# A change to a kernel

A Trainium2 kernel in Tile. Each change is traced through the code before it is run; then its result is given, and at the end why.

## The inputs

From the reference program:

~~~python
D_MODEL = 1024
BATCH = 1
SEQ = 1024
DEPTH = 2
N_MIXERS = 2
N_ATTN_LAYERS = (DEPTH + 1) // 2
N_HGRN_LAYERS = DEPTH // 2
ATTN_HEAD_DIM = 64
ATTN_HEADS = D_MODEL // ATTN_HEAD_DIM
DILATED_PATTERNS = ((128, 1), (512, 4), (2048, 16))
N_GROUPS = len(DILATED_PATTERNS)
ROPE_THETA = 10000.0
HGRN_EXPAND = 128
HGRN_HEADS = D_MODEL // HGRN_EXPAND
HGRN_DK = HGRN_EXPAND
HGRN_DV = D_MODEL // HGRN_HEADS
HGRN_CHUNK = 64
D_FF = 4 * D_MODEL
LN_EPS = 1e-5
RMS_EPS = 1e-6
DEEPNORM_ALPHA = (2 * DEPTH) ** 0.25
DEEPNORM_BETA = (8 * DEPTH) ** -0.25
kernel_name = 'hybrid_dilated_attn_hgrn2_deepnorm'
F32 = jnp.float32
_drawn_inputs = setup_inputs
def setup_inputs(seed: int = 0) -> dict:
    key = jax.random.key(seed)
    ks = jax.random.split(key, 13)
    d_attn_in = N_GROUPS * 3 * ATTN_HEADS * ATTN_HEAD_DIM
    d_attn_out = ATTN_HEADS * ATTN_HEAD_DIM
    d_hgrn_in = 2 * HGRN_HEADS * HGRN_DK + HGRN_HEADS * HGRN_DV
    d_hgrn_out = HGRN_HEADS * HGRN_DV
    nrm = lambda k, shape, scale: jax.random.normal(k, shape, F32) * scale
    return {
        'x': nrm(ks[0], (BATCH, SEQ, D_MODEL), 1.0),
        'attn_w_in': nrm(ks[1], (N_ATTN_LAYERS, D_MODEL, d_attn_in), D_MODEL ** -0.5),
        'attn_w_out': nrm(ks[2], (N_ATTN_LAYERS, d_attn_out, D_MODEL), d_attn_out ** -0.5 * DEEPNORM_BETA),
        'hgrn_w_in': nrm(ks[3], (N_HGRN_LAYERS, D_MODEL, d_hgrn_in), D_MODEL ** -0.5),
        'hgrn_w_out': nrm(ks[4], (N_HGRN_LAYERS, d_hgrn_out, D_MODEL), d_hgrn_out ** -0.5 * DEEPNORM_BETA),
        'hgrn_norm_g': 1.0 + nrm(ks[5], (N_HGRN_LAYERS, d_hgrn_out), 0.02),
        'lb_logits': nrm(ks[6], (DEPTH, HGRN_HEADS * HGRN_DK), 0.1),
        'ln_mix_g': 1.0 + nrm(ks[7], (DEPTH, D_MODEL), 0.02),
        'ln_mix_b': nrm(ks[8], (DEPTH, D_MODEL), 0.02),
        'ln_ffn_g': 1.0 + nrm(ks[9], (DEPTH, D_MODEL), 0.02),
        'ln_ffn_b': nrm(ks[10], (DEPTH, D_MODEL), 0.02),
        'ffn_w_up': nrm(ks[11], (DEPTH, D_MODEL, D_FF), D_MODEL ** -0.5),
        'ffn_w_down': nrm(ks[12], (DEPTH, D_FF, D_MODEL), D_FF ** -0.5 * DEEPNORM_BETA),
    }
def setup_inputs(seed=0):
    import zlib
    import numpy as np
    out = dict(_drawn_inputs(seed))
    spreads = {}
    factors = {'hgrn_norm_g': 60.239, 'lb_logits': 8.0}
    for name, (base, spread) in spreads.items():
        noise = np.random.default_rng([zlib.crc32(name.encode()), seed]).standard_normal(out[name].shape)
        drawn = base * np.exp(spread * noise) if base else spread * noise
        out[name] = __import__('jax').numpy.asarray(drawn.astype(out[name].dtype))
    for name, factor in factors.items():
        out[name] = (out[name] * factor).astype(out[name].dtype)
    return out
~~~

## The kernel

This version passes the check below. Parts that the changes do not touch are left out, as marked.

~~~python
import math
from contextlib import ExitStack
import concourse.bass as bass
import concourse.tile as tile
from concourse import mybir
from concourse.masks import make_identity
from concourse._compat import with_exitstack
F32 = mybir.dt.float32
F32R = mybir.dt.float32r
U8 = mybir.dt.uint8
AF = mybir.ActivationFunctionType
ALU = mybir.AluOpType
AX = mybir.AxisListType
P = 128
D = 1024
S = 1024
NK = D // P
# ... lines 18 to 26 left out
RMS_EPS = 1e-6
CH = 64
NCH = S // CH
NSLOT = 50
# ... lines 31 to 41 stand in the diff
LOADDN = 8
SPLITDN = 2
SPLIT3 = 4
SHIFT = 4
# ... lines 46 to 57 left out
def trunk_kernel(
    ctx: ExitStack,
    tc: tile.TileContext,
    x: bass.AP,
    xT: bass.AP,
# ... lines 63 to 68 stand in the diff
    ln_mix_g: bass.AP,
    ln_mix_b: bass.AP,
    ln_ffn_g: bass.AP,
    ln_ffn_b: bass.AP,
    w_up: bass.AP,
    w_down: bass.AP,
    cos_t: bass.AP,
    sin_t: bass.AP,
    masks: bass.AP,
    cmask: bass.AP,
    smask: bass.AP,
    bsel: bass.AP,
    out: bass.AP,
):
    nc = tc.nc
    cp = ctx.enter_context(tc.tile_pool(name="cp", bufs=1))
# ... lines 85 to 87 left out
    ps = ctx.enter_context(tc.tile_pool(name="ps", bufs=1, space=bass.MemoryType.PSUM))
    dp = ctx.enter_context(tc.tile_pool(name="dp", bufs=1, space=bass.MemoryType.DRAM))
    def U(name, dt=F32):
        return up.tile([P, 1024], dt, name=name, tag="u")
    def bank(tag, name):
        return ps.tile([P, 512], F32, name=name, tag=tag, bufs={"mm": 3, "s": 2, "pt": 2, "o": 1}[tag])
    def small(shape, name, bufs=4, dt=F32):
        return sp.tile(shape, dt, name=name, tag=name, bufs=bufs)
    act = nc.scalar.activation
    class in_order:
        def __init__(self, engines):
            self.engines = engines
# ... lines 100 to 116 left out
    one = cp.tile([P, 1], F32, name="one")
    nc.gpsimd.memset(one, 1.0)
    def split(raw, hi, lo):
        act(hi, raw, AF.Copy)
        nc.vector.tensor_sub(lo, raw, hi.bitcast(F32))
    def w_load(ap, name):
        raw = U(name + "r")
        nc.sync.dma_start(raw, ap)
        hi = U(name + "h", F32R)
        lo = U(name + "l", F32R)
        split(raw, hi, lo)
        return hi, lo
    class XT:
        def __init__(self, name):
            self.hi = [U(name + "h", F32R) for _ in range(NK // 2)]
            self.lo = [U(name + "l", F32R) for _ in range(NK // 2)]
        def h(self, k, c=slice(0, 512)):
            return self.hi[k // 2][:, (k % 2) * 512 + c.start:(k % 2) * 512 + c.stop]
        def l(self, k, c=slice(0, 512)):
            return self.lo[k // 2][:, (k % 2) * 512 + c.start:(k % 2) * 512 + c.stop]
    def new_xT(half, name):
        return XT(name)
    def proj(w, xs):
        wh = w[0].rearrange("p (k c) -> p k c", c=P)
        wl = w[1].rearrange("p (k c) -> p k c", c=P)
        o = bank("mm", "pmm")
        for k in range(NK):
            nc.tensor.matmul(o, wh[:, k], xs.h(k), start=k == 0, stop=False)
            nc.tensor.matmul(o, wh[:, k], xs.l(k), start=False, stop=False)
            nc.tensor.matmul(o, wl[:, k], xs.h(k), start=False, stop=k == NK - 1)
        return o
    def rows(ps_t, a, w, t, dm, ks, start, stop):
        n = len(ks)
        for i, k in enumerate(ks):
            ah, al = a[k]
            wh, wl = w[k][:2]
# ... lines 153 to 160 left out
    def ln_math(z, gB, bB, store=None):
        st = small([P, 2, 6], "lnst")
# ... lines 163 to 180 left out
        act(z, z, AF.Copy, scale=w[:, 3:4])
        nc.gpsimd.tensor_add(z, z, bB)
    def z_tr(z):
        out_ = []
        for j in range(2):
            pt = bank("pt", "lnpt")
# ... lines 187 to 189 left out
            out_.append(pt)
        return out_
    def put(his, los, src, c, eng=None):
        src = src.rearrange("p (k c) -> p k c", c=P)
        for i in range(2):
            hi = his[i].rearrange("p (k c) -> p k c", c=512)[:, :, c]
            lo = los[i].rearrange("p (k c) -> p k c", c=512)[:, :, c]
            act(hi, src[:, 2 * i:2 * i + 2], AF.Copy)
            (eng or nc.vector).tensor_sub(lo, src[:, 2 * i:2 * i + 2], hi.bitcast(F32))
    def ln_tr(t, z, xs):
        x_ = xs[t // 4]
        c = slice((t % 4) * P, (t % 4) * P + P)
# ... lines 202 to 209 stand in the diff
                                 [U(f"{self.name}{n}l", F32R) for _ in range(2)])
            return self.parts[n]
        def h(self, n, k):
            return self.parts[n][0][k // 2][:, (k % 2) * 512:(k % 2) * 512 + 512]
        def l(self, n, k):
            return self.parts[n][1][k // 2][:, (k % 2) * 512:(k % 2) * 512 + 512]
# ... lines 216 to 219 left out
        def add(self, t, z):
            half, c = t // 4, slice((t % 4) * P, (t % 4) * P + P)
            first = not self.seen or self.seen[0] == half
            self.seen.append(half)
            v, g = nc.vector, nc.gpsimd
            p0, p1 = z_tr(z)
            def scratch(n):
                return wp.tile([P, 512], F32, name=f"fs{n}", tag="p" if n % 2 else "pts")
            def put_(n, src, eng=None):
                put(*self.tiles(n), src, c, eng)
            if half == 0:
# ... lines 231 to 236 stand in the diff
                act(self.keep(a, t), p0, AF.Copy)
                act(self.keep(b, t), p1, AF.Copy)
                return
            t1, t2, t3, t4 = (scratch(n) for n in (1, 2, 3, 4))
            if half == 1:
                w12 = scratch(0)
                act(w12, p0, AF.Copy)
                v.tensor_sub(t3, p1, w12)
                g.tensor_sub(t1, w12, self.keep("11", t))
                put_("T3", t3)
                v.tensor_sub(t2, p1, t1)
                put_("T1", t1)
                g.tensor_sub(t4, self.keep("21", t), t2)
            else:
                b22 = self.keep("22", t)
                v.tensor_sub(t1, self.keep("12", t), p0)
                g.tensor_sub(t3, b22, self.keep("12", t))
                g.tensor_sub(t2, b22, t1)
                put_("T1", t1)
                v.tensor_sub(t4, p1, t2)
                put_("T3", t3)
            put_("T2", t2)
            put_("T4", t4)
    def parts_of(src, name):
        t = U(name, F32R)
        split(src, t[:, 0:512], t[:, 512:1024])
        return t
    def attention(pre, hc):
# ... lines 265 to 274 left out
        L, R = slice(0, 512), slice(512, 1024)
# ... lines 276 to 286 left out
        def make_T(i):
# ... lines 288 to 295 left out
            src = {1: "11", 2: "21", 6: "T2", 7: "T3", 3: "22", 5: "T1", 4: "T4"}[i]
            src = xc.pop(src) if src == "T3" or src == "T4" else xc[src] if src in xc else xr[src]
# ... lines 298 to 326 left out
        raw, H = {}, {}
# ... lines 328 to 339 left out
        comb = {}
        def split_w_(n):
# ... lines 342 to 356 left out
            src = a[{2: 1, 1: 0, 7: 2, 4: 3}[i]] if i in (2, 1, 7, 4) else comb[gi, j][0 if i == 5 else 1]
# ... lines 358 to 393 left out
        def pieces(pr, g, qT, kT, vT, og, sS):
            st = {}
            def has_prev(b):
                return (g == 0 and b > 0) or (g == 1 and b % 2 == 1)
            def vtrans():
                vn = U("vn")
# ... lines 400 to 406 left out
            def qk(b0):
                sb = [bank("s", "s").rearrange("p (b k) -> p b k", b=2) for _ in range(2)]
                for j in range(2):
# ... lines 410 to 413 left out
                    for h in range(2):
                        nc.tensor.matmul(sb[h][:, j, :n], qT[h * HD:(h + 1) * HD, b * P:(b + 1) * P],
                                         kT[h * HD:(h + 1) * HD, k0:k0 + n], start=True, stop=True,
                                         skip_group_check=True)
# ... lines 418 to 543 left out
        oN = []
        fill = {}
        def at(slot, f):
            fill.setdefault(slot, []).append(f)
# ... lines 548 to 554 left out
        def product(n):
            gi, i, j = seq[n]
            begin, end = i in (2, 1, 5), i in (2, 4, 3)
# ... lines 558 to 561 left out
            for k in range(4):
                wh, wl = w[:, k * P:(k + 1) * P], w[:, 512 + k * P:512 + (k + 1) * P]
# ... lines 564 to 602 left out
        def unit_work(gi, a, base):
# ... lines 604 to 611 left out
            def begin():
# ... lines 613 to 622 left out
            if g == GORD[-1]:
                steps = combine(pr, ml[pr])
# ... lines 625 to 629 left out
        order = in_order((mybir.EngineType.PE, mybir.EngineType.DVE))
# ... lines 631 to 651 left out
        for n in range(len(seq)):
# ... lines 653 to 679 left out
            if n % 21 == 14:
                last = gi == len(groups) - 1
                base = n + 7
                work = [unit_work(gi, a, base) for a in range(2)]
                for a in range(2):
                    adds, rope_of, core, stats, mix = work[a]
                    steps = [f for t in range(2) for f in (lambda rope_of=rope_of, t=t: rope_of(t),
                                                           lambda adds=adds, t=t: adds[t][0](),
                                                           lambda adds=adds, t=t: adds[t][1]())]
                    if last:
                        both = [lambda f=f: (f[0](), f[1]()) for f in (steps[1:3], steps[4:6])]
# ... lines 691 to 707 left out
        (ra, ca, sa, _), (rb, cb, sb_, mx) = tail
# ... lines 709 to 714 left out
    class Out:
        def __init__(self, w_dram, name, mixer):
            self.w_dram, self.name, self.mixer = w_dram, name, mixer
            self.w, self.raw, self.xo = {}, {}, [None, None]
# ... lines 719 to 722 left out
        def pre_steps(self, oN):
# ... lines 724 to 728 left out
            def steps():
# ... lines 730 to 745 left out
        def load(self, k, oN, h):
            if k >= SPILL[self.mixer]:
                self.raw[k] = oN[k]
                return
            self.raw[k] = U("onr")
            c = slice(h * 512, h * 512 + 512)
            nc.sync.dma_start(self.raw[k][:, c], oN[k][:, c])
# ... lines 753 to 756 left out
        def pre(self, oN):
            for k in range(NPRE):
                self.load(k, oN, 0)
                self.load_w(k)
            for k in range(NPRE):
                self.split_k(k, 0)
    def outproj_ln(pr, oN, fill, resid, gB_ap, bB_ap, keep):
# ... lines 764 to 779 left out
        def load_z(t):
            while len(z) <= min(t, 7):
                zt = U("z")
                nc.sync.dma_start(zt, resid(len(z)))
                z.append(zt)
        load_z(2)
        parts = {}
        total = max(len(fill), 1)
        count = [0, 0]
        ticks = 3 * nka + 5 * 7
        def tick():
            count[0] += 1
            while fill and count[1] * ticks < count[0] * total:
                for f in fill.pop(0):
                    f()
                count[1] += 1
        def stage_a(tiles, ks):
            os = [bank("mm", "pmm") for _ in tiles]
            for k in ks:
                for (t, dm), o in zip(tiles, os):
                    rows(o, a, w, t, dm, (k,), k == ks[0], k == ks[-1])
                    tick()
            for (t, dm), o in zip(tiles, os):
                c = slice(dm * 512, dm * 512 + 512)
# ... lines 804 to 812 stand in the diff
        ks = list(range(nka))
        stage_a([(0, 0), (1, 0), (2, 0)], ks)
        for n, (t, dm) in enumerate([(0, 1), (1, 1), (2, 1), (3, 0), (3, 1)]):
            load_z(max(t, 1) + 1)
            if n in (1, 3) and len(w) < NK:
                k = len(w)
# ... lines 819 to 825 stand in the diff
            stage_a([(t, dm)], ks)
            if n >= EARLY[pr.mixer]:
                second(2)
        while len(w) < NK:
# ... lines 830 to 832 left out
        while fill:
            for f in fill.pop(0):
                f()
        for k in range(len(ks), NK):
            pr.raw[k] = oN[k]
# ... lines 838 to 840 left out
        second(NK)
        xn = Fast(name + "f")
        def tr(t):
            xn.add(t, z[t])
# ... lines 845 to 873 left out
        late = []
# ... lines 875 to 877 left out
    def ffn(li, xf, late, res, gB_ap, bB_ap, last, pre=None):
        hd = hds[li]
        SRC = ("A11", "A12", "S4", "A22", "S1", "S2", "S3")
        NB = ("11", "21", "22", "T4", "T1", "T2", "T3")
        NP = NFF // 2
        v, g = nc.vector, nc.gpsimd
        L, R = slice(0, 512), slice(512, 1024)
# ... lines 885 to 887 left out
        raw, comb, H = {}, {}, {}
        st = [{} for _ in range(NP)]
# ... lines 890 to 904 left out
        def split_up(n):
# ... lines 906 to 908 left out
            wa = raw[key(p, 0, i)]
# ... lines 910 to 913 left out
            wb = raw[key(p, 1, i)]
# ... lines 915 to 932 left out
        def low_up():
            while lows:
                t, src = lows.pop(0)
# ... lines 936 to 955 left out
        def product_up(n):
            p, i = seq[n]
            o, w, b = acc(p, i), H.pop((p, i)), NB[i - 1]
            begin, end = i in (1, 6, 5, 4), i in (2, 7, 4, 3)
            for k in range(4):
                wh, wl = w[:, k * P:(k + 1) * P], w[:, 512 + k * P:512 + (k + 1) * P]
# ... lines 962 to 981 left out
                    v.tensor_add(c22, st[p]["C"], u3)
# ... lines 983 to 1003 left out
        ORD = (1, 6, 7, 5, 4, 2)
        PASS = ((0, 1), (2,), (3,))
        steps = [(i, j, (0, 1, 2, 3)) for i in ORD for j in range(NP)]
# ... lines 1007 to 1012 left out
        def load_down(n):
            if n >= len(steps):
                return
            i, j, qs = steps[n]
# ... lines 1017 to 1055 left out
        def split_step(n):
            i, j, qs = steps[n]
# ... lines 1058 to 1086 left out
        cur = {}
        def product_down(n):
            i, j, qs = steps[n]
# ... lines 1090 to 1092 left out
            if j == 0 and i in (6, 2):
                cur["y"] = [bank(t, "pdy") for t in ("s", "s", "pt", "pt")]
            o = cur["y" if i in (6, 7, 4, 2) else "x"]
            begin, end = j == 0 and i in (1, 5, 6, 2), j == NP - 1 and i in (1, 2, 3, 4)
            for n_, q in enumerate(qs):
                h, l = sh[:, n_ * P:(n_ + 1) * P], sl[:, n_ * P:(n_ + 1) * P]
                nc.tensor.matmul(o[q], h, T_[:, L], start=begin, stop=False, skip_group_check=True)
                if n not in begun:
                    begun[n] = list(nc.cur_bb.bb.instructions)[-1].name
                nc.tensor.matmul(o[q], h, T_[:, R], start=False, stop=False, skip_group_check=True)
                nc.tensor.matmul(o[q], l, T_[:, L], start=False, stop=end, skip_group_check=True)
        z, sb, norm, todo = {}, {}, {}, []
# ... lines 1105 to 1109 left out
            for t in range(q0, q0 + 4):
                z[t] = U("z")
                nc.sync.dma_start(z[t], res[t * P:(t + 1) * P, :])
        def mix(t, c, other):
# ... lines 1114 to 1134 stand in the diff
            if j == 8 and i == 7:
                residual(4)
            if j == 8 and i == 5:
                residual(0)
# ... lines 1139 to 1141 left out
            if j == NP - 1:
                if i == 1:
                    for q in range(4):
                        act(piece("p1", q), x_[q], AF.Copy)
                elif i == 6:
                    for q in range(4):
                        v.tensor_add(piece("u2", q), y_[q], piece("p1", q))
                elif i == 7:
                    for q in range(4):
                        v.tensor_add(piece("u3", q), y_[q], piece("p1", q))
                        todo.append(lambda q=q: mix(4 + q, L, piece("p1", q)))
                        todo.append(lambda q=q: mix(4 + q, R, piece("u3", q)))
                elif i == 5:
                    for q in range(4):
                        todo.append(lambda q=q: plus(4 + q, R, x_[q]))
                        todo.append(lambda q=q: mix(q, L, piece("p1", q)))
                        todo.append(lambda q=q: mix(q, R, piece("u2", q)))
                elif i == 4:
                    for q in range(4):
                        plus(4 + q, L, y_[q])
                        todo.extend([None, lambda q=q: norm_of(4 + q), None])
                elif i == 2:
                    for q in range(4):
                        plus(q, L, y_[q])
                    if not last:
                        for q in (4, 5):
                            todo.extend([None, None, lambda q=q: tr(q), None, None])
                        todo.extend([None] * 7)
                    else:
                        todo.extend([None] * 17)
                elif qs == PASS[0]:
# ... lines 1173 to 1194 stand in the diff
                    f()
        for n in range(LOADUP):
            load_up(n)
        for n in range(SPLITUP):
            split_up(n)
        low_up()
        order = in_order((mybir.EngineType.PE, mybir.EngineType.DVE, mybir.EngineType.SP, ))
        for n in range(len(seq)):
            if n == 2 * NAHEAD:
                order.__enter__()
# ... lines 1205 to 1208 left out
            f = late.pop(0) if late else None
# ... lines 1210 to 1218 left out
        order.__exit__()
        order = in_order(())
        order.__enter__()
        for n in range(len(steps)):
            load_down(n + LOADDN)
            product_down(n)
            split_down(n + SPLITDN)
            if n + SPLIT3 < len(steps) and len(steps[n + SPLIT3][2]) == 1:
                split_down(n + SPLITDN + 1)
# ... lines 1228 to 1234 stand in the diff
        cc = {}
        def c8(name):
            cc[name] = cp.tile([P, 8], F32, name="hc_" + name)
            return cc[name]
# ... lines 1239 to 1244 left out
        act(e, e, AF.Exp)
# ... lines 1246 to 1254 left out
        v.tensor_scalar(oml, lb, -1.0, 1.0, op0=ALU.mult, op1=ALU.add)
# ... lines 1256 to 1266 left out
        A = safe_ln(lb, "A")
        cut(A, lb, "Am")
        C = safe_ln(oml, "C")
        dd = c8("dd")
        v.tensor_scalar(dd, oml, -1.0, 1.0, op0=ALU.mult, op1=ALU.add)
# ... lines 1272 to 1276 left out
        v.tensor_mul(C, C, dd)
        v.tensor_mul(iz, iz, lb)
        v.tensor_sub(C, C, iz)
        cut(C, oml, "Cm")
        CA = c8("CA")
        v.tensor_sub(CA, C, A)
        g = cp.tile([P, 8], F32, name="hg")
        nc.sync.dma_start(g, hgrn_g)
        cm = cp.tile([P, 512], U8, name="cm")
        cmf = wp.tile([P, 512], F32, name="cmf", tag="p")
# ... lines 1287 to 1310 stand in the diff
                    pt = bank("pt", "hpt")
                    for i in range(4):
                        b = j * 4 + i
                        nc.tensor.transpose(pt[:, i * P:(i + 1) * P], src[:, b * P:(b + 1) * P], ident)
                    act(d[:, j * 512:(j + 1) * 512], pt, AF.Copy)
                st[name] = d
            def amat(j):
                s = bank("s", "as")
                for i in range(4):
                    t = j * 4 + i
                    nc.tensor.matmul(s[:, i * P:(i + 1) * P], kd[:, t * P:(t + 1) * P], qd[:, t * P:(t + 1) * P],
                                     start=True, stop=True, skip_group_check=True)
                nc.vector.copy_predicated(aTs[j], cm, s)
            def kv(j):
                if j == 0:
                    st["S"] = [U("stA"), U("stB")]
                kb = [bank("s" if j else "pt", "kvps") for _ in range(2)]
                cs = [c for c in range(j * 8, j * 8 + 8) if c < NCH - 1]
                for c in cs:
                    r = slice((c % 2) * CH, (c % 2) * CH + CH)
                    t = c // 2
                    nc.tensor.matmul(kb[c % 2][:, (t % 4) * P:(t % 4 + 1) * P], st["k2n"][r, t * P:(t + 1) * P],
                                     st["vn"][r, t * P:(t + 1) * P], start=True, stop=True, skip_group_check=True)
                for c in cs:
                    dst = state(c + 1)
                    kvc = kb[c % 2][:, (c // 2 % 4) * P:(c // 2 % 4 + 1) * P]
                    if c == 0:
                        nc.vector.tensor_copy(dst, kvc)
                    else:
                        nc.vector.scalar_tensor_tensor(dst, state(c), dec[:, c:c + 1], kvc,
                                                       op0=ALU.mult, op1=ALU.add)
            def state(c):
                return st["S"][c // 8][:, (c % 8) * P:(c % 8 + 1) * P]
            def omat(j):
                o = bank("o" if j == 0 else "s", "ho")
                for i in range(4):
                    t = j * 4 + i
                    cs = slice(i * P, (i + 1) * P)
                    nc.tensor.matmul(o[:, cs], aTs[j][:, cs], st["vn"][:, t * P:(t + 1) * P],
                                     start=True, stop=False, skip_group_check=True)
                    for c in (2 * t, 2 * t + 1):
                        if c == 0:
                            continue
                        nc.tensor.matmul(o[(c % 2) * CH:(c % 2) * CH + CH, cs], qd[:, c * CH:(c + 1) * CH],
                                         state(c), start=False, stop=c % 2 == 1, skip_group_check=True)
                sq = wp.tile([P, 512], F32, name="sq", tag="p")
                act(sq, o, AF.Square)
                w = small([P, 4, 4], "rms")
                nc.vector.tensor_reduce(w[:, 0], sq.rearrange("p (t e) -> p t e", e=P), axis=AX.X, op=ALU.add)
                nc.vector.tensor_scalar(w[:, 0], w[:, 0], 1.0 / P, RMS_EPS, op0=ALU.mult, op1=ALU.add)
                act(w[:, 1], w[:, 0], AF.Ln)
                act(w[:, 1], w[:, 1], AF.Exp, scale=-0.5)
                nc.vector.tensor_mul(w[:, 2], w[:, 0], w[:, 1])
                nc.vector.tensor_mul(w[:, 2], w[:, 2], w[:, 1])
                nc.vector.tensor_scalar(w[:, 2], w[:, 2], -0.5, 1.5, op0=ALU.mult, op1=ALU.add)
                nc.vector.tensor_mul(w[:, 3], w[:, 2], w[:, 1])
                on = wp.tile([P, 512], F32, name="on", tag="pts")
                nc.vector.tensor_mul(on.rearrange("p (t e) -> p t e", e=P), o.rearrange("p (t e) -> p t e", e=P),
                                     w[:, 3].unsqueeze(2).broadcast_to([P, 4, P]))
# ... lines 1370 to 1463 stand in the diff
    x3d = dp.tile([S, D], F32, name="x3d")
    x5d = dp.tile([S, D], F32, name="x5d")
    pr = Out(w_attn_out, "a", 0)
    hc = []
    oN, fill = attention(pr.pre_steps, hc)
# ... lines 1469 to 1478 stand in the diff
def _constants():
    import numpy as np
    f = np.float32
    half = HD // 2
# ... lines 1483 to 1494 left out
    cm = ((kj >= qi) & (kj // CH == qi // CH)).astype(f)
    cmask = np.tile(cm, (1, 4))
    sm = np.ones((P, S), f)
    sm[:, ::CH] = 0.0
# ... lines 1499 to 1501 left out
    return {"cos_t": cos_t, "sin_t": sin_t, "masks": masks, "cmask": cmask, "smask": sm, "bsel": bsel}
def _arrays(inputs):
    import numpy as np
    i = {k: np.asarray(v) for k, v in inputs.items()}
    def cols(w):
        n = w.shape[-1] // P
        return w.reshape(NK, P, n, P).transpose(2, 1, 0, 3).reshape(n, P, NK * P)
    x = i["x"][0]
    xt = x.T.reshape(NK, P, 2, 512).transpose(2, 1, 0, 3).reshape(2, P, NK * 512)
    arr = {
        "x": x,
# ... lines 1513 to 1519 stand in the diff
        "ln_mix_g": i["ln_mix_g"],
        "ln_mix_b": i["ln_mix_b"],
        "ln_ffn_g": i["ln_ffn_g"],
        "ln_ffn_b": i["ln_ffn_b"],
        "w_up": np.stack([cols(i["ffn_w_up"][l]) for l in range(2)]),
        "w_down": i["ffn_w_down"].reshape(2, NFF, P, D),
    }
    arr.update(_constants())
    return {k: np.ascontiguousarray(v) for k, v in arr.items()}
def kernel(**inputs):
# ... lines 1530 to 1535 left out
    arrays = {f"in_{k}_dram": v for k, v in _arrays(inputs).items()}
    args = [nc.dram_tensor(k, v.shape, _mybir.dt.from_np(v.dtype), kind="ExternalInput").ap()
            for k, v in arrays.items()]
    o = nc.dram_tensor("out_0_dram", (S, D), F32, kind="ExternalOutput").ap()
# ... lines 1540 to 1543 left out
~~~

## The check

Each version is built for the chip and then run in the instruction-level simulator with its race detector on. The run must end, and the outputs must be finite and agree with the reference within bounds. A version can fail by a data race, a semaphore race, a deadlock, NaN or inf, wrong values, a read of memory that it has not written, or a refusal by the build. The simulator fills memory that was never written with NaN and refuses most reads of bytes that still belong to an earlier tile. Tile gives a tile its slot at its first write; tiles of one tag take their slots in the order in which the code first writes them, while other ready work may be reordered; a deadlock over slots is found when the kernel is built. The race detector takes semaphore waits and drains, with what follows from them, as order. Queue order serves between TensorE's matmuls and transposes, except in the row-tile case below; on another engine it does not order a compute instruction's write after an earlier compute instruction's read, whatever the distance. It also counts as data races, when nothing orders them, two engines on one PSUM bank and 32-partition quadrant, reads included; two matmuls from different row tiles of one tiling mode into one bank and quadrant; and two Pool instructions in which different Q7 cores both read or both write the same 16 partitions, the cores being counted from each operand's start partition. A wait on an engine's compute instruction covers its earlier compute instructions. Most reads of SBUF or PSUM bytes last written under another tensor's name are refused, padding included.

## Change 1, to the kernel above

~~~diff
--- before.py
+++ after.py
@@ -31,11 +31,15 @@
 NPRE = 2
 PREA = 3
 SPILL = (6, 5)
-NKA = (6, 7)
+NKA = (6, 6)
 EARLY = (2, 0)
 NAHEAD = 8
 NSTAY = 4
 LATE = 2
+LATEH = 2
+LOADH = 5
+SPLITH = 3
+LAG = 6
 LOADUP = 6
 SPLITUP = 3
 HOLD = 5
@@ -63,6 +67,7 @@
     w_attn: bass.AP,
     w_attn_out: bass.AP,
     w_hgrn: bass.AP,
+    w_hgrn_v: bass.AP,
     w_hgrn_out: bass.AP,
     hgrn_g: bass.AP,
     lb_logits: bass.AP,
@@ -202,8 +207,8 @@
         for j, pt in enumerate(z_tr(z)):
             put(x_.hi[2 * j:2 * j + 2], x_.lo[2 * j:2 * j + 2], pt, c)
     class Fast:
-        def __init__(self, name):
-            self.name, self.parts, self.raw, self.seen = name, {}, {}, []
+        def __init__(self, name, all4=False):
+            self.name, self.all4, self.parts, self.raw, self.seen = name, all4, {}, {}, []
         def tiles(self, n):
             if n not in self.parts:
                 self.parts[n] = ([U(f"{self.name}{n}h", F32R) for _ in range(2)],
@@ -231,6 +236,8 @@
                 put_("11", p0)
                 put_("21", p1)
             else:
+                if self.all4:
+                    put_("12", p0)
                 put_("22", p1)
             if first:
                 a, b = ("11", "21") if half == 0 else ("12", "22")
@@ -804,9 +811,11 @@
                 nc.vector.scalar_tensor_tensor(z[t][:, c], z[t][:, c], ALPHA, o, op0=ALU.mult, op1=ALU.add)
                 parts[t, dm] = ks
         ahead = [k for k in range(NK)]
+        def ready(k):
+            return len(oN) > k and oN[k] is not None
         def second(n):
             for _ in range(n):
-                if ahead and len(oN) > ahead[0]:
+                if ahead and ready(ahead[0]):
                     k = ahead.pop(0)
                     pr.load(k, oN, 1)
                     split_k(k, 1)
@@ -819,7 +828,7 @@
                 pr.load_w(k)
                 pr.split_w(k, 1)
             k = len(ks)
-            if k < 7 and len(oN) > k and k < len(w):
+            if k < 7 and ready(k) and k < len(w):
                 pr.raw[k] = oN[k]
                 split_k(k, 0)
                 ks = ks + [k]
@@ -1114,21 +1123,16 @@
             v.scalar_tensor_tensor(z[t][:, c], z[t][:, c], ALPHA, other, op0=ALU.mult, op1=ALU.add)
         def plus(t, c, o):
             v.tensor_add(z[t][:, c], o, z[t][:, c])
-        xn = [None, None]
+        xn = None if last else Fast(f"f{li}n", True)
         def tr(t):
-            if xn[t // 4] is None:
-                xn[t // 4] = new_xT(t // 4, f"f{li}n")
-            ln_tr(t, z[t], xn)
+            xn.add(t ^ 4, z[t])
         def norm_of(t):
             if last:
                 ln_math(z[t], norm["g"], norm["b"], out[t * P:(t + 1) * P, :])
                 return
             ln_math(z[t], norm["g"], norm["b"])
             nc.sync.dma_start(x3d[t * P:(t + 1) * P, :], z[t])
-        def finish(t):
-            norm_of(t)
-            if not last:
-                tr(t)
+        step = lambda: next(pre, None)
         def after(n):
             i, j, qs = steps[n]
             x_, y_ = cur.get("x"), cur.get("y")
@@ -1173,22 +1177,22 @@
                     for q in qs:
                         plus(q, R, x_[q])
                     if last:
-                        todo.extend([None, lambda: finish(0), None, None, None, None, lambda: finish(1), None])
+                        todo.extend([None, lambda: norm_of(0), None, None, None, None, lambda: norm_of(1), None])
                     else:
-                        todo.extend([None, lambda: tr(6), None, lambda: finish(0), None, None, None,
-                                     lambda: tr(7), None, lambda: finish(1), None, None, None])
+                        todo.extend([None, lambda: tr(6), step, lambda: norm_of(0), step, step, step,
+                                     lambda: tr(7), step, lambda: norm_of(1), step, step, step])
                 elif qs == PASS[1]:
                     plus(qs[0], R, x_[qs[0]])
-                    todo.extend([None, lambda: finish(2)])
-                    if pre:
-                        todo.append(pre)
+                    todo.extend([None, lambda: norm_of(2)])
+                    if not last:
+                        todo.extend([None, step, None, step])
                 else:
                     plus(qs[0], R, x_[qs[0]])
                     while todo:
                         f = todo.pop(0)
                         if f:
                             f()
-                    finish(qs[0])
+                    norm_of(qs[0])
             elif todo:
                 f = todo.pop(0)
                 if f:
@@ -1228,7 +1232,13 @@
                 split_down(n + SPLIT3)
             after(n)
         order.__exit__()
-        return xn, []
+        late = []
+        if not last:
+            for _ in pre:
+                pass
+            for t in range(4):
+                late += [lambda t=t: tr(t)] + [None] * LATEH
+        return xn, late
     def hgrn_consts():
         lg = cp.tile([P, 2, 8], F32, name="lg")
         nc.sync.dma_start(lg, lb_logits)
@@ -1287,24 +1297,69 @@
         nc.sync.dma_start(cmf, cmask)
         v.tensor_copy(cm, cmf)
         return A, C, CA, g, cm
-    class GateW:
+    class HgrnW:
         def __init__(self):
-            self.order = [(hd, t) for hd in range(8) for t in (1, 0, 2)]
-            self.loaded = {}
-        def prefetch(self, i):
-            if i < len(self.order) and i not in self.loaded:
-                hd, t = self.order[i]
-                self.loaded[i] = w_load(w_hgrn[t * 8 + hd], "w")
-    def hgrn(xs, late, consts, pre, gw):
+            self.raw, self.H, self.comb = {}, {}, {}
+        def load_v(self, ch, k2):
+            t = self.raw[ch, k2] = U("wvr")
+            nc.sync.dma_start(t.rearrange("p (k c) -> p k c", c=512),
+                              w_hgrn_v[2 * k2:2 * k2 + 2, :, ch * 512:ch * 512 + 512].rearrange("k p c -> p k c"))
+        def split_v(self, ch, k):
+            r = (k % 2) * 512
+            self.H[ch, k] = parts_of(self.raw[ch, k // 2][:, r:r + 512], "wv")
+        def v_steps(self, ch):
+            for n in range(10):
+                if n % 2 == 0 and n < 8:
+                    self.load_v(ch, n // 2)
+                if n >= 2:
+                    self.split_v(ch, n - 2)
+                yield
+        def load(self, i, p):
+            f, q = w_hgrn[8 + p], w_hgrn[p]
+            if i == 2:
+                t = self.raw["A", p] = U("wa")
+                nc.sync.dma_start(t, f)
+            elif i == 5:
+                t = self.raw["B", p] = U("wb")
+                nc.sync.dma_start(t, q)
+        def split(self, i, p):
+            L, R = slice(0, 512), slice(512, 1024)
+            v = nc.vector
+            a, b = self.raw["A", p], self.raw.get(("B", p))
+            if i == 5:
+                t = self.comb[p] = U("wc")
+                v.tensor_add(t[:, L], b[:, L], b[:, R])
+                v.tensor_sub(t[:, R], t[:, L], a[:, L])
+                src = t[:, L]
+            elif i == 1:
+                src = a[:, L]
+            elif i == 2:
+                src = a[:, R]
+            elif i == 6:
+                src = self.comb[p][:, R]
+            elif i == 3:
+                src = self.comb[p][:, L]
+                v.tensor_sub(src, a[:, R], self.comb[p][:, R])
+            elif i == 7:
+                src = b[:, L]
+                v.tensor_sub(src, a[:, L], src)
+            else:
+                src = b[:, R]
+            self.H[i, p] = parts_of(src, "H")
+    def hgrn(xf, late, consts, pre, hw):
         A, C, CA, gT, cm = consts
+        v = nc.vector
+        L, R = slice(0, 512), slice(512, 1024)
         aTt = U("aT")
         nc.gpsimd.memset(aTt, 0.0)
         aTs = [aTt[:, 0:512], aTt[:, 512:1024]]
         sm = U("smask")
         nc.sync.dma_start(sm, smask)
-        order, loaded, prefetch = gw.order, gw.loaded, gw.prefetch
-        def head_pieces(hd, kd, kd2, qd, vT, dec, oNt):
+        def head_pieces(hd, kd, kd2, qd, dec, oN):
             st = {}
+            def values():
+                st["vn"] = U("vn")
+                nc.sync.dma_start(st["vn"].rearrange("p (t c) -> p t c", c=P), vd[hd])
             def trans(src, name):
                 d = U(name)
                 for j in range(2):
@@ -1370,94 +1425,156 @@
                 st["on", j] = on
             def otr(j):
                 on = st.pop(("on", j))
+                if j == 0:
+                    st["oN"] = U("oN")
+                oNt = st["oN"]
                 pt = bank("pt", "opt")
                 for i in range(4):
                     nc.tensor.transpose(pt[:, i * P:(i + 1) * P], on[:, i * P:(i + 1) * P], ident)
                 act(oNt[:, j * 512:(j + 1) * 512], pt, AF.Identity, scale=gT[:, hd:hd + 1])
-                if hd < SPILL[1] and j == 1:
-                    nc.sync.dma_start(ond[1, hd], oNt)
-            return [
-                [lambda: trans(vT, "vn"), lambda: amat(0), lambda: amat(1), lambda: trans(kd2, "k2n")],
-                [lambda: kv(0)],
-                [lambda: kv(1), lambda: omat(0)],
-                [lambda: omat(1)],
-                [],
-                [lambda: otr(0), lambda: otr(1)],
-            ]
+                if j == 1:
+                    if hd < SPILL[1]:
+                        nc.sync.dma_start(ond[1, hd], oNt)
+                    oN[hd] = ond[1, hd] if hd < SPILL[1] else oNt
+            return {
+                2: [values],
+                LAG: [lambda: amat(0), lambda: amat(1)],
+                LAG + 1: [lambda: trans(kd2, "k2n")],
+                LAG + 2: [lambda: kv(0)],
+                LAG + 3: [lambda: kv(1)],
+                LAG + 4: [lambda: omat(0)],
+                LAG + 5: [lambda: omat(1)],
+                LAG + 6: [lambda: otr(0), lambda: otr(1)],
+            }
+        def gates_f(p, z, cur):
+            a1 = U("a1")
+            act(a1, z, AF.Abs)
+            act(a1, a1, AF.Exp, scale=-1.0)
+            act(a1, a1, AF.Ln, bias=one)
+            ls = U("ls")
+            v.scalar_tensor_tensor(ls, z, 0.0, a1, op0=ALU.min, op1=ALU.subtract)
+            v.scalar_tensor_tensor(z, z, 0.0, a1, op0=ALU.max, op1=ALU.add)
+            act(a1, ls, AF.Abs, bias=CA[:, p:p + 1])
+            act(a1, a1, AF.Exp, scale=-1.0)
+            act(a1, a1, AF.Ln, bias=one)
+            v.tensor_scalar(ls, ls, C[:, p:p + 1], A[:, p:p + 1], op0=ALU.add, op1=ALU.max)
+            v.tensor_add(ls, ls, a1)
+            v.tensor_tensor_scan(a1, sm, ls, 0.0, op0=ALU.mult, op1=ALU.add)
+            b = a1
+            bl = b.rearrange("p (c i) -> p c i", i=CH)[:, :, CH - 1:CH]
+            v.tensor_add(z, z, b)
+            act(ls, z, AF.Exp, bias=C[:, p:p + 1], scale=-1.0)
+            zv = z.rearrange("p (c i) -> p c i", i=CH)
+            v.tensor_tensor(zv, bl.broadcast_to([P, NCH, CH]), zv, op=ALU.subtract)
+            act(z, z, AF.Exp, bias=C[:, p:p + 1])
+            dec = small([P, NCH], "dec", 3)
+            act(dec, bl.rearrange("p c i -> p (c i)"), AF.Exp)
+            cur.update(kd=ls, kd2=z, dec=dec, b=b)
+        def gates_q(p, q, cur):
+            a3 = U("a3")
+            act(a3, q, AF.Abs)
+            act(a3, a3, AF.Exp, scale=-1.0)
+            act(a3, a3, AF.Ln, bias=one)
+            v.scalar_tensor_tensor(a3, q, 0.0, a3, op0=ALU.min, op1=ALU.subtract)
+            v.tensor_add(a3, a3, cur["b"])
+            act(a3, a3, AF.Exp)
+            v.tensor_mul(q, q, a3)
+            cur["qd"] = q
         oN = []
-        pend = []
-        prefetch(0)
-        n = 0
-        for hd in range(8):
-            e = {}
-            slots = [(t, h) for t in (1, 0, 2) for h in range(2)]
-            if hd == 0:
-                slots = [(1, 1), (0, 1), (2, 1), (1, 0), (0, 0), (2, 0)]
-                for i in range(3):
-                    prefetch(i)
-            seen = set()
-            cur = {}
-            for t, h in slots:
-                bi = hd * 3 + (1, 0, 2).index(t)
-                prefetch(bi)
-                prefetch(bi + 1)
-                if t not in e:
-                    e[t] = U(("qe", "ze", "vTh")[t])
-                if bi == len(order) - 1 and h == 1 and hd:
-                    pre(oN)
-                o = proj(loaded[bi], xs[h])
-                act(e[t][:, h * 512:(h + 1) * 512], o, AF.Copy)
-                both = (t, 1 - h) in seen
-                seen.add((t, h))
-                if pend:
-                    for f in pend.pop(0):
-                        f()
-                if late:
-                    late.pop(0)()
-                if both and t == 1:
-                    z = e[1]
-                    a1 = U("a1")
-                    act(a1, z, AF.Abs)
-                    act(a1, a1, AF.Exp, scale=-1.0)
-                    act(a1, a1, AF.Ln, bias=one)
-                    ls = U("ls")
-                    nc.vector.scalar_tensor_tensor(ls, z, 0.0, a1, op0=ALU.min, op1=ALU.subtract)
-                    nc.vector.scalar_tensor_tensor(z, z, 0.0, a1, op0=ALU.max, op1=ALU.add)
-                    act(a1, ls, AF.Abs, bias=CA[:, hd:hd + 1])
-                    act(a1, a1, AF.Exp, scale=-1.0)
-                    act(a1, a1, AF.Ln, bias=one)
-                    nc.vector.tensor_scalar(ls, ls, C[:, hd:hd + 1], A[:, hd:hd + 1], op0=ALU.add, op1=ALU.max)
-                    nc.vector.tensor_add(ls, ls, a1)
-                    nc.vector.tensor_tensor_scan(a1, sm, ls, 0.0, op0=ALU.mult, op1=ALU.add)
-                    b = a1
-                    bl = b.rearrange("p (c i) -> p c i", i=CH)[:, :, CH - 1:CH]
-                    nc.gpsimd.tensor_add(z, z, b)
-                    act(ls, z, AF.Exp, bias=C[:, hd:hd + 1], scale=-1.0)
-                    zv = z.rearrange("p (c i) -> p c i", i=CH)
-                    nc.vector.tensor_tensor(zv, bl.broadcast_to([P, NCH, CH]), zv, op=ALU.subtract)
-                    act(z, z, AF.Exp, bias=C[:, hd:hd + 1])
-                    dec = small([P, NCH], "dec", 2)
-                    act(dec, bl.rearrange("p c i -> p (c i)"), AF.Exp)
-                    cur.update(kd=ls, kd2=z, dec=dec, b=b)
-                if both and t == 0:
-                    q = e[0]
-                    a3 = U("a3")
-                    act(a3, q, AF.Abs)
-                    act(a3, a3, AF.Exp, scale=-1.0)
-                    act(a3, a3, AF.Ln, bias=one)
-                    nc.vector.scalar_tensor_tensor(a3, q, 0.0, a3, op0=ALU.min, op1=ALU.subtract)
-                    nc.gpsimd.tensor_add(a3, a3, cur["b"])
-                    act(a3, a3, AF.Exp)
-                    nc.vector.tensor_mul(q, q, a3)
-                    cur["qd"] = q
-            for i in range(3):
-                del loaded[hd * 3 + i]
-            oNt = U("oN")
-            oN.append(ond[1, hd] if hd < SPILL[1] else oNt)
-            new = head_pieces(hd, cur["kd"], cur["kd2"], cur["qd"], e[2], cur["dec"], oNt)
-            pend = [(pend[i] if i < len(pend) else []) + new[i] for i in range(len(new))]
-        return oN, pend
+        plan = [("v", ch, h, q, s_) for ch, h in ((1, 0), (0, 0), (0, 1), (1, 1)) for q in range(4) for s_ in range(2)]
+        plan += [(2, 0), (5, 0)]
+        for p in range(8):
+            plan += [(1, p), (3, p), (6, p)] + [(2, p + 1)] * (p < 7) + [(7, p)] + [(5, p + 1)] * (p < 7) + [(4, p)]
+        NB = ("11", "21", "22", "T4", "T1", "T2", "T3")
+        F, Q, B, cur, vt = {}, {}, {}, {}, {}
+        events = {}
+        def value_rows(ch, h, q, s_):
+            if s_ == 0:
+                B["v"] = bank("mm", "pmm")
+            o = B["v"]
+            c = slice(q * P, q * P + P)
+            for kk in range(4):
+                n, w = ("11", "21", "12", "22")[2 * h + s_], hw.H[ch, s_ * 4 + kk]
+                nc.tensor.matmul(o, xf.h(n, kk)[:, c], w[:, L], start=s_ == 0 and kk == 0, stop=False)
+                nc.tensor.matmul(o, xf.h(n, kk)[:, c], w[:, R], start=False, stop=False)
+                nc.tensor.matmul(o, xf.l(n, kk)[:, c], w[:, L], start=False, stop=s_ == 1 and kk == 3)
+            if s_:
+                t = q if h else 4 + q
+                if q % 2 == 0:
+                    vt[0] = U("vt")
+                dst = vt[0][:, (q % 2) * 512:(q % 2) * 512 + 512]
+                act(dst, o, AF.Copy)
+                nc.sync.dma_start(vd[4 * ch:4 * ch + 4, :, t, :].rearrange("h p c -> p h c"),
+                                  dst.rearrange("p (h c) -> p h c", c=P))
+        def product(i, p):
+            if i in (2, 1, 5):
+                B[i, p] = bank("mm", "pmm")
+            o = B[{2: 2, 1: 1, 6: 1, 7: 1, 4: 1, 5: 5, 3: 5}[i], p]
+            w, n = hw.H.pop((i, p)), NB[i - 1]
+            begin, end = i in (2, 1, 5), i in (2, 4, 3)
+            for k in range(4):
+                wh, wl = w[:, k * P:(k + 1) * P], w[:, 512 + k * P:512 + (k + 1) * P]
+                nc.tensor.matmul(o, wh, xf.h(n, k), start=begin and k == 0, stop=False, skip_group_check=True)
+                nc.tensor.matmul(o, wh, xf.l(n, k), start=False, stop=False, skip_group_check=True)
+                nc.tensor.matmul(o, wl, xf.h(n, k), start=False, stop=end and k == 3, skip_group_check=True)
+            if i == 2:
+                F[p] = U("ze")
+                act(F[p][:, R], o, AF.Copy)
+            elif i == 1:
+                v.tensor_add(F[p][:, R], o, F[p][:, R])
+            elif i == 5:
+                Q[p] = U("qe")
+                act(Q[p][:, L], o, AF.Copy)
+            elif i == 3:
+                act(F[p][:, L], o, AF.Copy)
+            elif i == 6:
+                v.tensor_add(F[p][:, L], o, F[p][:, L])
+            elif i == 7:
+                v.tensor_add(Q[p][:, L], o, Q[p][:, L])
+            else:
+                act(Q[p][:, R], o, AF.Copy)
+        def at(n, f):
+            events.setdefault(n, []).append(f)
+        vsteps = {0: hw.v_steps(0), 16: hw.v_steps(1)}
+        steps = None
+        for n, job in enumerate(plan):
+            if n in vsteps:
+                steps = vsteps[n]
+            if steps:
+                next(steps, None)
+            if n + LOADH < len(plan) and len(plan[n + LOADH]) == 2:
+                hw.load(*plan[n + LOADH])
+            if n == len(plan) - 4:
+                pre(oN)
+            if len(job) == 5:
+                value_rows(*job[1:])
+            else:
+                product(*job)
+            if late:
+                f = late.pop(0)
+                if f:
+                    f()
+            if len(job) == 2:
+                i, p = job
+                if i == 6:
+                    cur[p] = {}
+                    gates_f(p, F[p], cur[p])
+                elif i == 4:
+                    gates_q(p, Q[p], cur[p])
+                    oN.append(None)
+                    c_ = cur.pop(p)
+                    for k, fs in head_pieces(p, c_["kd"], c_["kd2"], c_["qd"], c_["dec"], oN).items():
+                        for f in fs:
+                            at(n + k, f)
+            for f in events.pop(n, []):
+                f()
+            if n + SPLITH < len(plan) and len(plan[n + SPLITH]) == 2:
+                hw.split(*plan[n + SPLITH])
+        assert not late
+        last = max(events)
+        return oN, [events.get(n, []) for n in range(len(plan), last + 1)]
     ond = dp.tile([2, NK, P, S], F32, name="ond")
+    vd = dp.tile([8, P, NK, P], F32, name="vd")
     hds = [dp.tile([7, NFF // 2, P, 512], F32, name=f"hd{i}") for i in range(2)]
     p1d = dp.tile([2, NAHEAD, P, 512], F32, name="p1d")
     x1d = dp.tile([S, D], F32, name="x1d")
@@ -1469,10 +1586,10 @@
     xf, late = outproj_ln(pr, oN, fill, lambda t: x[t * P:(t + 1) * P, :],
                           ln_mix_g[0], ln_mix_b[0], x1d)
     hc = hc[0]
-    gw = GateW()
-    xs, late = ffn(0, xf, late, x1d, ln_ffn_g[0], ln_ffn_b[0], False, lambda: gw.prefetch(0))
+    hw = HgrnW()
+    xf, late = ffn(0, xf, late, x1d, ln_ffn_g[0], ln_ffn_b[0], False, hw.v_steps(1))
     pr = Out(w_hgrn_out, "h", 1)
-    oN, fill = hgrn(xs, late, hc, pr.pre, gw)
+    oN, fill = hgrn(xf, late, hc, pr.pre, hw)
     xf, late = outproj_ln(pr, oN, fill, lambda t: x3d[t * P:(t + 1) * P, :],
                           ln_mix_g[1], ln_mix_b[1], x5d)
     ffn(1, xf, late, x5d, ln_ffn_g[1], ln_ffn_b[1], True)
@@ -1513,7 +1630,8 @@
         "xT": xt,
         "w_attn": cols(i["attn_w_in"][0]),
         "w_attn_out": i["attn_w_out"][0].reshape(NK, P, D),
-        "w_hgrn": cols(i["hgrn_w_in"][0]),
+        "w_hgrn": cols(i["hgrn_w_in"][0][:, :2 * D]),
+        "w_hgrn_v": i["hgrn_w_in"][0][:, 2 * D:].reshape(NK, P, D),
         "w_hgrn_out": i["hgrn_w_out"][0].reshape(NK, P, D),
         "hgrn_g": i["hgrn_norm_g"][0].reshape(8, P).T,
         "lb_logits": i["lb_logits"].reshape(2, 8, P).transpose(2, 0, 1),
~~~

### Trace

1. Hunks in order.
   - Constants: `NKA` becomes (6, 6); `LATEH`, `LOADH`, `SPLITH`, `LAG` are new.
   - Signature: `w_hgrn_v`.
   - `Fast`: an `all4` flag, which adds part "12".
   - `outproj_ln`: `ready(k)` tests for `None` in `oN`.
   - `ffn`: `xn` becomes a `Fast`, `tr` adds `t ^ 4`, `step` pulls from `pre`, and `tr(0..3)` go to `late`.
   - `HgrnW` replaces `GateW`: raw, comb and H tiles, all tag "u".
   - `head_pieces`: `vn` is read from DRAM `vd`, pieces are keyed by lag, `oN[hd]` is set in `otr`.
   - `hgrn`: value rows, then seven products per head; `dec` has 3 buffers.
   - Host arrays: the value weights are separate.

2. Token halves. `xn.add(t ^ 4, z[t])` sends tokens 4..7 to half 0 and 0..3 to half 1. Half 0 is first (`tr(4)`, `tr(5)`, `tr(6)`, `tr(7)`), so `keep("11")` and `keep("21")` are written before half 1 reads them. Column 128*(t%4) is the same under `t ^ 4`. In `value_rows`, `t = q if h else 4 + q` agrees, and half 0 results go to `R`, which is tokens 512..1023.

3. Is the product algebra right? A11 and A12 are the halves of `w_hgrn[8 + p]`, A21 and A22 those of `w_hgrn[p]`. `split(5)` forms S1 = A21+A22 and S2 = S1-A11; `split(3)` forms S4 = A12-S2 after S1 was copied out; `split(7)` forms A11-A21 in b's left half, after S1 was made. T1 = B12-B11, T2 = B22-T1, T3 = B22-B12, T4 = B21-T2.
   - F right: M2, plus the bank at M1, gives C11.
   - F left: M5+M3, plus M1+M6, gives C12.
   - Q left: M5, plus M1+M6+M7, gives C22.
   - Q right: M1+M6+M7+M4, with T4 negated, gives C21.
   The M5 copy reads its bank before product 3 adds to it, and the M1 reads precede 6, 7 and 4. All four are right.

4. PSUM flags. Only i in (2, 1, 5) with k == 0 starts a bank, and each open group has a whole bank, so no start clears another group's bits. The Trainium skill's PSUM page allows a synchronised read of a partial sum inside a group. Tag "mm" has three slots: 1,p with 2,p+1 and 5,p+1 fills them, and 4,p ends 1,p before 1,p+1 starts. `B["v"]` spans two successive jobs. This closes.

5. Value weights. `v_steps(1)` is drained by `for _ in pre`, so `H[1, k]` exists at job 0. `v_steps(0)` at n=0 splits k at n=2+k; job 8 needs k 0..3 and job 9 needs k=7, split at n=9 before `value_rows`. `v_steps(1)` at n=16 splits k at 18+k; job 25 needs k=7, split at 25. Half 1 rows begin at n=16, while `late` runs `tr` at n=0, 3, 6, 9. `late` has 12 entries, so the assert holds.

6. Key collision: `H[1, k]` for values and `H[1, p]` for products share one dict. The first product write to such a key is `split(1, 0)` at n=31, since plan[34] = (1, 0), and it comes after job 31. Later `H[1, p]` are written before `pop`. No mix-up.

7. `vd` layout. The write is `vd[4 * ch:4 * ch + 4, :, t, :]` from [P, 4, 128]; the read is `vd[hd]` as [P, 8, 128] into "p (t c)". All 64 blocks are written by n=31; the first `values` is at n=40+2. Both pass through a Tile DRAM tile, so the dependency is tracked. Token-major vn matches the old transposed vT.

8. Is `oN[k]` None when used? (4, p) is at 40+7p for p<7, at 87 for p=7; the plan has 88 jobs. `otr` is 12 later: head 5 at 87, inside the loop; head 6 at 94, head 7 at 99. So 0..5 are set on return, and `NKA[1]` = 6 needs exactly these. Keys 6 and 7 are guarded by `ready`, and the loop over `range(len(ks), NK)` follows the drain of `fill`. `pre(oN)` at n=84 needs 0 and 1, set at 52 and 59. The left-out start of `outproj_ln` is not seen.

9. Shared `aT`. Usually `omat(1)` at +11 precedes the next `amat` at +13. For heads 6 and 7, `omat(1)` is at 93 and `amat` at 87+6=93; head 6's entry was appended first, so it reads first. `dec`: written at +3 and +10 for the next two heads against a last read at +9, within 3.

10. Slots of tag "u", 50 by `NSLOT`. Does `tr(0)` fit? Live: xf 32, z[1..3] 3, kept halves (8 x 2 KiB, four tiles if in this tag; its lines are left out), H[1] 8, aT, smask, one value raw: 32+3+4+8+2+1 = 50. z[0] is free after its transposes. It fits exactly.

11. At n=1 `vt` makes 51. Is that a deadlock? `tr(1)`, `tr(2)` and `tr(3)` need no new "u" tile, since all parts exist, so they may run while `vt` waits and then free z tiles and kept halves. The suspicion of step 10 turned to job 1 closes there. At n=22: 34 + 8 + 5 + 2 + 1 = 50.

12. Steady heads: 34 fixed, 16 left. At job (4, p), before it: A 2, B 1, comb 1, H 3, F 3, Q 3, a1, ls, vn = 16. The matmuls free one H before `a3`, 16 again; afterwards a1 and a3 go, k2n comes and the older F goes. After B's load and the two state tiles: 16. The next H makes 17, but `kv(1)`, `omat(0)` and `omat(1)` need no new "u" tile and free five. Then vn, a1, ls, comb, H and F reach 16; at product 5 the H is freed before Q is written, 16. No cycle appears.

13. `ffn` ends. `step` is used only when `not last`; `pre=None` in layer 1 never reaches `next`. The z_tr banks come after `plus(q, L, y_[q])` released the y banks. `finish` has no printed use left. Slot totals inside `ffn` cannot be formed, as several piece tiles are left out.

14. Operands. PSUM is read only by ScalarE and VectorE; the added z+b moves from GpSimd to VectorE on SBUF. PSUM sums are formed with one PSUM input. Host array order matches the signature.

15. No fault is met. The riskiest place is the 50 slots at `tr(0)` and in the head rhythm; it closes on `z_tr(z)` freeing z[0] and on `omat` needing no new slot. Residual risk is the unseen `keep`, the `ffn` slot total and the start of `outproj_ln`. The forecast is a pass.

Verdict before the run: it passes the check (chance of passing: 77 in 100).

### Result

The version passed the check.

## Why change 1 passed

A near version read memory that it had not written, or went out of bounds:

~~~text
RuntimeError: Attempt to read data for sbuf tensor oN_18365 (id: 2447) accessed memory that's potentially conflicting with
  - wb_18371 (line 96, id: 2450)
~~~

From that version to this one (the hunks that bear on the fault; one other is left out):

~~~diff
--- before.py
+++ after.py
@@ -40,5 +40,5 @@
 LOADH = 5
 SPLITH = 3
-LAG = 7
+LAG = 6
 LOADUP = 6
 SPLITUP = 3
@@ -812,7 +812,9 @@
                 parts[t, dm] = ks
         ahead = [k for k in range(NK)]
+        def ready(k):
+            return len(oN) > k and oN[k] is not None
         def second(n):
             for _ in range(n):
-                if ahead and len(oN) > ahead[0]:
+                if ahead and ready(ahead[0]):
                     k = ahead.pop(0)
                     pr.load(k, oN, 1)
@@ -827,5 +829,5 @@
                 pr.split_w(k, 1)
             k = len(ks)
-            if k < 7 and len(oN) > k and k < len(w):
+            if k < 7 and ready(k) and k < len(w):
                 pr.raw[k] = oN[k]
                 split_k(k, 0)
@@ -1424,21 +1426,25 @@
             def otr(j):
                 on = st.pop(("on", j))
+                if j == 0:
+                    st["oN"] = U("oN")
+                oNt = st["oN"]
                 pt = bank("pt", "opt")
                 for i in range(4):
                     nc.tensor.transpose(pt[:, i * P:(i + 1) * P], on[:, i * P:(i + 1) * P], ident)
                 act(oNt[:, j * 512:(j + 1) * 512], pt, AF.Identity, scale=gT[:, hd:hd + 1])
-                if hd < SPILL[1] and j == 1:
-                    nc.sync.dma_start(ond[1, hd], oNt)
-            return [
-                [values],
-                [lambda: amat(0), lambda: amat(1)],
-                [lambda: trans(kd2, "k2n")],
-                [lambda: kv(0)],
-                [lambda: kv(1)],
-                [lambda: omat(0)],
-                [lambda: omat(1)],
-                [],
-                [lambda: otr(0), lambda: otr(1)],
-            ]
+                if j == 1:
+                    if hd < SPILL[1]:
+                        nc.sync.dma_start(ond[1, hd], oNt)
+                    oN[hd] = ond[1, hd] if hd < SPILL[1] else oNt
+            return {
+                2: [values],
+                LAG: [lambda: amat(0), lambda: amat(1)],
+                LAG + 1: [lambda: trans(kd2, "k2n")],
+                LAG + 2: [lambda: kv(0)],
+                LAG + 3: [lambda: kv(1)],
+                LAG + 4: [lambda: omat(0)],
+                LAG + 5: [lambda: omat(1)],
+                LAG + 6: [lambda: otr(0), lambda: otr(1)],
+            }
         def gates_f(p, z, cur):
             a1 = U("a1")
@@ -1556,10 +1562,9 @@
                 elif i == 4:
                     gates_q(p, Q[p], cur[p])
-                    oNt = U("oN")
-                    oN.append(ond[1, p] if p < SPILL[1] else oNt)
+                    oN.append(None)
                     c_ = cur.pop(p)
-                    for k, fs in enumerate(head_pieces(p, c_["kd"], c_["kd2"], c_["qd"], c_["dec"], oNt)):
+                    for k, fs in head_pieces(p, c_["kd"], c_["kd2"], c_["qd"], c_["dec"], oN).items():
                         for f in fs:
-                            at(n + LAG + k, f)
+                            at(n + k, f)
             for f in events.pop(n, []):
                 f()
~~~

The place most easily broken is the hand-over of a head's output tile. Here `st["oN"] = U("oN")` stands in `otr` at `j == 0`, and `oN[hd]` becomes a tile or a DRAM slice only at `j == 1`, after both halves are written in trace order. Until then the entry is `None`, and `ready(k)` refuses it in `second` and in the growth of `ks`.

The jobs (4, p) stand at 40 + 7p up to p = 6, and at 87 for p = 7. With `LAG = 6`, `otr` comes 12 jobs later, so head 5 finishes at 75 + 12 = 87, the last job of the loop. `NKA[1]` = 6 therefore finds heads 0 to 5 written. Heads 6 and 7, at 94 and 99, are issued from `fill`, and `ready` refuses each until its own `otr` entry there has run.

The near version put `oNt` into `oN` at (4, p) and tested only the length. Its `otr` came at 7 + 8 = 15 jobs, so head 5, the first unspilled one, was due at 90, after the loop, in `fill`. A reader could thus be traced before the write. The message names a read of `oN_18365` conflicting with `wb_18371`, bytes that may belong to another tile; the head is not named, and head 5 is the likely one. The refusal rule comes from the check's text and the message, the order from the code.

On a chip. No chip run of this version is shown, and a pass in the simulator leaves that open.

The trace in hindsight. Step 8 decided it: it placed `otr` 12 jobs after (4, p), head 5 at 87 inside the 88 jobs, heads 6 and 7 at 94 and 99 behind `ready`. Step 15 ranked the 50 slots as riskiest, yet the near version broke on what step 8 had closed. The sums of step 12 do not list `U("oN")`, and do not count the output projection's early loads; the pass settles that the build found no slot deadlock. Steps 10 and 13 rested partly on the left-out lines of `keep` and of the piece tiles, and step 8 left the start of `outproj_ln` open; the pass settles these for the build and the simulated run.

To carry over. When writes of a tile are deferred into a later work list, compute the job at which each list entry is really written, and check that every reader either comes after that write in the trace or tests for it, and not only for the length of the list.
